# A change to a kernel

A Trainium2 kernel in Tile. Each change is traced through the code before it is run; then its result is given, and at the end why.

## The inputs

From the reference program:

~~~python
D_MODEL = 1024
BATCH = 1
SEQ = 1024
DEPTH = 1
HEAD_DIM = 64
A_HEADS = 8
B_HEADS = 8
IDX_HEADS = 8
IDX_DIM = 64
DILATED_PATTERNS = ((128, 1), (512, 4), (2048, 16))
TOPK_MAX = 256
D_A = A_HEADS * HEAD_DIM
D_B = B_HEADS * HEAD_DIM
D_FF = ((8 * D_MODEL + 767) // 768) * 256
ROPE_THETA = 10000.0
RMS_EPS = 1e-6
BLOCK = 128
ATTN_SCALE = HEAD_DIM ** -0.5
IDX_SCALE = (IDX_DIM ** -0.5) * (IDX_HEADS ** -0.5)
IN_SPLITS = (D_A, D_A, D_A, D_B, HEAD_DIM, HEAD_DIM, IDX_HEADS * IDX_DIM, IDX_DIM, IDX_HEADS, D_MODEL, D_MODEL)
IN_OFFSETS = tuple(int(o) for o in np.cumsum(IN_SPLITS)[:-1])
D_IN = int(sum(IN_SPLITS))
MLA_HEADS = 4
MLA_NOPE = 128
MLA_ROPE = 64
MLA_V = 128
Q_LORA = D_MODEL // 4
KV_LORA = D_MODEL // 8
MLA_QK = MLA_NOPE + MLA_ROPE
MLA_WIDTH = MLA_HEADS * MLA_V
DIFF_HEADS = 4
DIFF_D = 64
DIFF_V = 2 * DIFF_D
DIFF_QK_WIDTH = DIFF_HEADS * 2 * DIFF_D
DIFF_WIDTH = DIFF_HEADS * DIFF_V
MIX_WIDTH = MLA_WIDTH + DIFF_WIDTH
D_FF_2 = 4 * D_MODEL
def setup_inputs(seed=0):
    out = dict(first_inputs(seed))
    for name, value in second_inputs(seed + 1).items():
        if name != "x":
            out[name + "_2"] = value
    return out
def setup_inputs(seed=0):
    import zlib
    import numpy as np
    out = dict(_drawn_inputs(seed))
    spreads = {}
    factors = {'norm_mix': 4.861,
     'norm_ffn': 2.951,
     'attn_norm_w_2': 2.816,
     'q_a_norm_w_2': 8.0,
     'kv_a_norm_w_2': 8.0,
     'mla_q_norm_w_2': 8.0,
     'mla_k_norm_w_2': 8.0,
     'diff_q_norm_w_2': 5.674,
     'diff_k_norm_w_2': 6.226,
     'diff_out_norm_w_2': 41.178,
     'mlp_norm_w_2': 9.195}
    for name, (base, spread) in spreads.items():
        noise = np.random.default_rng([zlib.crc32(name.encode()), seed]).standard_normal(out[name].shape)
        drawn = base * np.exp(spread * noise) if base else spread * noise
        out[name] = __import__('jax').numpy.asarray(drawn.astype(out[name].dtype))
    for name, factor in factors.items():
        out[name] = (out[name] * factor).astype(out[name].dtype)
    return out
~~~

## The kernel

This version passes the check below. Parts that the changes do not touch are left out, as marked.

~~~python
import math
from contextlib import ExitStack
import numpy as np
import concourse.bass as bass
import concourse.tile as tile
from concourse import mybir
from concourse.masks import make_identity
F32 = mybir.dt.float32
F32R = mybir.dt.float32r
BF16 = mybir.dt.bfloat16
I32 = mybir.dt.int32
AF = mybir.ActivationFunctionType
ALU = mybir.AluOpType
AX = mybir.AxisListType
P = 128
T = 1024
NT = T // P
D = 1024
KD = D // P
# ... lines 20 to 22 left out
D_FF = 2816
D_FF2 = 4096
TOPK = 256
IDX_SCALE = (64 ** -0.5) * (8 ** -0.5)
MLA_SCALE = 192 ** -0.5
LAM_INIT = 0.8 - 0.6 * math.exp(0.0)
# ... lines 29 to 35 stand in the diff
    k, n = w.shape
    kc = k // P
    per = max(1, KD // kc)
    nc_ = n // P
    b = w.reshape(kc, P, nc_ // per, per, P).transpose(2, 1, 3, 0, 4)
    return np.ascontiguousarray(b.reshape(nc_ // per, P, per * kc * P))
def _down_tiles(w, groups):
    out = []
    for c0, n in groups:
        out.append(_tiles(w[c0 * P:(c0 + n) * P]))
# ... lines 46 to 52 left out
def _rope_cols(base, heads, width=HD, off=0, group=4):
    cols = []
    for g in range(heads // group):
        for half in range(2):
            for f in range(32):
                for h in range(group):
                    cols.append(base + (g * group + h) * width + off + half * 32 + f)
# ... lines 60 to 71 left out
def _constants():
# ... lines 73 to 82 left out
    mult = ((dist <= 128).astype(int) + ((dist % 4 == 0) & (dist <= 512))
            + ((dist % 16 == 0) & (dist <= 2048)))
    mult = np.where(dist >= 0, mult, 0)
    c["amask"] = np.where(mult > 0, 8.0 * np.log(np.maximum(mult, 1)), NEG).astype(f32)
    c["tri"] = np.where(np.arange(P)[None, :] <= p, 0.0, NEG).astype(f32)
# ... lines 88 to 105 left out
def prepare(inp):
# ... lines 107 to 110 left out
    pair = np.arange(32)
# ... lines 112 to 119 left out
    o["w_va"] = _v_tiles(w[:, 1024:1536])
# ... lines 121 to 135 left out
    rope = _rope_cols(0, 4, width=192, off=128)
# ... lines 137 to 162 left out
class Core:
    def __init__(self, ctx, tc):
        self.tc, self.nc, self.ctx = tc, tc.nc, ctx
        self.const = ctx.enter_context(tc.tile_pool(name="const", bufs=1))
        self.wpool = ctx.enter_context(tc.tile_pool(name="wpool", bufs=3))
        self.small = ctx.enter_context(tc.tile_pool(name="small", bufs=2))
        self.dram = ctx.enter_context(tc.tile_pool(name="dscr", bufs=1, space=bass.MemoryType.DRAM))
        self.psum_ctx = None
        self.banks(g=2, t=2, o=2)
# ... lines 172 to 176 left out
    def load_const(self, src, shape, name, dtype=F32):
# ... lines 178 to 180 left out
    def banks(self, **tags):
        if self.psum_ctx is not None:
            self.psum_ctx.close()
        self.psum_ctx = ExitStack()
        self.ctx.callback(self.psum_ctx.close)
        self.nbufs = tags
        self.psum = self.psum_ctx.enter_context(
            self.tc.tile_pool(name="psum", bufs=1, space=bass.MemoryType.PSUM))
    def g(self):
        return self.psum.tile([P, T], F32, name="g", tag="g", bufs=self.nbufs["g"])
    def bank(self, tag):
        return self.psum.tile([P, 512], F32, name=tag, tag=tag, bufs=self.nbufs[tag])
    def load_w(self, src, n=T):
# ... lines 194 to 201 left out
    def split(self, hi, lo, src, scale=None, eng=None):
        nc = self.nc
        if scale is None:
            nc.scalar.activation(hi, src, AF.Copy)
            (eng or nc.vector).tensor_sub(lo, src, hi.bitcast(F32))
        else:
            nc.scalar.activation(hi, src, AF.Copy, scale=scale)
            nc.vector.scalar_tensor_tensor(lo, src, scale, hi.bitcast(F32),
                                           op0=ALU.mult, op1=ALU.subtract)
    def gemm_steps(self, ps, terms, m=P, halves=(0, 1)):
        nc = self.nc
        last = len(terms) - 1
        for k, (wh, wl, xh, xl) in enumerate(terms):
# ... lines 215 to 223 left out
    def gemm(self, ps, terms, m=P):
        for _ in self.gemm_steps(ps, terms, m):
            pass
    def manual_pe(self):
        return self.tc.manual_schedule(engines={mybir.EngineType.PE})
    def chunk(self, src, xs):
        ps = self.g()
        for _ in self.chunk_steps(ps, src, xs):
            pass
        return ps
    def chunk_steps(self, ps, src, xs):
        hi, lo = self.load_w(src) if isinstance(src, bass.AP) else src
        return self.gemm_steps(ps, [(hi[:, k * P:(k + 1) * P], lo[:, k * P:(k + 1) * P], *xs[k])
                                    for k in range(KD)])
    def v_block(self, src, blk, xs):
        nc = self.nc
        ws = [self.load_w(src[blk * 2 + kh]) for kh in range(2)]
        for half in range(2):
            ps = self.g()
            for i in range(4):
                o = ps[:, i * 256:(i + 1) * 256]
                tk = slice((half * 4 + i) * P, (half * 4 + i + 1) * P)
                for k in range(KD):
                    hi, lo = ws[k // 4]
                    c = slice((k % 4) * 256, (k % 4 + 1) * 256)
                    xh, xl = xs[k]
                    nc.tensor.matmul(o, xh[:, tk], hi[:, c], start=(k == 0), stop=False)
                    nc.tensor.matmul(o, xl[:, tk], hi[:, c], start=False, stop=False)
                    nc.tensor.matmul(o, xh[:, tk], lo[:, c], start=False, stop=(k == KD - 1))
            yield half, ps
    def rsqrt_cols(self, out, src, scale):
        nc = self.nc
        n = src.shape[-1]
        v = self.small.tile([P, n], F32, name="rs_v", tag="rs_v")
        a = self.small.tile([P, n], F32, name="rs_a", tag="rs_a")
        nc.vector.tensor_scalar(v, src, scale, EPS, op0=ALU.mult, op1=ALU.add)
# ... lines 260 to 263 left out
        nc.vector.tensor_scalar(a, a, -0.5, 1.5, op0=ALU.mult, op1=ALU.add)
        nc.vector.tensor_mul(out, out, a)
    def col_sums(self, acc):
        ps = self.bank("t")
# ... lines 268 to 271 left out
    def row_sums(self, terms, m, pool):
        nc = self.nc
        row = pool.tile([4, T], F32, name="row", tag="row", bufs=1)
        for n in range(2):
            s = slice(n * 512, n * 512 + 512)
            ps = self.bank("o")
            for i, (sel, sq, rows) in enumerate(terms):
                nc.tensor.matmul(ps[:m], sel[:rows], sq[:rows, s], start=(i == 0),
                                 stop=(i == len(terms) - 1))
            nc.scalar.activation(row[:m, s], ps[:m], AF.Copy)
        out = self.bank("t")
# ... lines 283 to 286 left out
    def spread(self, cols, m=P, tag="o"):
        for n in range(2):
            ps = self.bank(tag)
            for i in range(4):
                self.nc.tensor.transpose(ps[:m, i * P:(i + 1) * P], cols(4 * n + i), self.ident)
            yield slice(n * 512, n * 512 + 512), ps[:m]
    def norm_rows(self, acc, rbc, scale, name):
        nc = self.nc
        rn = self.small.tile([P, NT], F32, name=name, tag=name, bufs=1)
        self.rsqrt_cols(rn, self.col_sums(acc), scale)
        for s, ps in self.spread(lambda t: rn[:, t:t + 1].to_broadcast([P, P])):
            nc.scalar.activation(rbc[:, s], ps, AF.Copy)
# ... lines 299 to 312 stand in the diff
            hi = pool.tile([P, T], F32R, name="sp_hi", tag=tag)
            lo = pool.tile([P, T], F32R, name="sp_lo", tag=tag)
            self.split(hi[:m], lo[:m], o[:m], scale=scale[i], eng=eng)
            nc.sync.dma_start(scr[i * m:(i + 1) * m, :], hi[:m].bitcast(F32))
            nc.sync.dma_start(scr[(2 + i) * m:(3 + i) * m, :], lo[:m].bitcast(F32))
    def load(self, view, pool, tag, bufs=None, n=T):
        t = pool.tile([P, T], F32R, name=tag, tag=tag, bufs=bufs)
        self.nc.sync.dma_start(t[:, :n].bitcast(F32), view)
        return t
    def load_twice(self, view, pool, tag, bufs=None):
        t = pool.tile([P, T], F32R, name=tag, tag=tag, bufs=bufs)
        self.nc.sync.dma_start(t[:64].bitcast(F32), view)
        self.nc.sync.dma_start(t[64:].bitcast(F32), view)
        return t
    def scores(self, s, w, t, terms):
        nc = self.nc
        for n0 in range(0, w, 512):
            n1 = min(n0 + 512, w)
            for i, (q, k) in enumerate(terms):
                nc.tensor.matmul(s[:, n0:n1], q[:, t * P:(t + 1) * P], k[:, n0:n1],
# ... lines 333 to 344 stand in the diff
        for b in range(2):
            for q in range(2):
                c = b * 256 + q * P
                nc.tensor.transpose(ps[:, c:c + P], tiles[q][:, (kb + b) * P:(kb + b + 1) * P],
                                    self.ident)
        hi = pool.tile([P, 512], F32R, name="pt_hi", tag="pth", bufs=3)
        lo = pool.tile([P, 512], F32R, name="pt_lo", tag="ptl", bufs=3)
        self.split(hi, lo, ps)
        return hi, lo
    def weighted(self, oc, tiles, nkb, vh, vl, pool):
        nc = self.nc
        for g in range(nkb // 2):
            hi, lo = self.transposed(tiles, 2 * g, pool)
            for b in range(2):
                c = slice(b * 256, b * 256 + 256)
                kb = 2 * g + b
                nc.tensor.matmul(oc, vh(kb), hi[:, c], start=(kb == 0), stop=False)
                if vl is not None:
                    nc.tensor.matmul(oc, vl(kb), hi[:, c], start=False, stop=False)
# ... lines 364 to 374 stand in the diff
                    tiles[pos][1]()
                    pos += 1
                last = n == len(job["groups"]) - 1
                waiting.append([group()] + ([job["done"]] if last else []))
                beyond = pos - sum(len(jobs[k]["scores"]) for k in range(i + 1))
                if pos < len(tiles) and beyond < ahead:
# ... lines 381 to 388 stand in the diff
        def scores(j, t):
            def emit():
                if "ops" not in state:
# ... lines 392 to 403 stand in the diff
            def emit():
                v = state["ops"][3]
                hi, lo = self.transposed([state[2 * j], state[2 * j + 1]], 2 * g, pool)
                def products():
                    if j % 2 == 0 and g == 0:
                        state["o"] = self.bank("o")
# ... lines 410 to 418 left out
        def done(j):
            def emit():
                if j % 2 == 0:
                    return
                cs = slice((j - 1) * 256, (j + 1) * 256)
                o = state["o"]
                half = pool.tile([P, 512], F32, name="half", tag="half", bufs=2)
# ... lines 426 to 435 stand in the diff
                for j in range(NT // 2)]
    def finish_pair(self, y, den, hi, lo, pool):
        nc = self.nc
        di = self.small.tile([P, NT, 2], F32, name="dinv", tag="dinv")
        nc.vector.reciprocal(di, den)
# ... lines 441 to 448 stand in the diff
        ts = sorted(sc)
        n = len(ts)
        mk = lambda name, dt: self.small.tile([P, n], dt, name=name, tag=name, bufs=1)
        u, cand, x, thr, ge = (mk(nm, I32) for nm in ("tk_u", "tk_c", "tk_x", "tk_t", "tk_g"))
        cnt, need = mk("tk_n", F32), mk("tk_m", F32)
        sign = -(1 << 31)
# ... lines 455 to 458 left out
        def count(op):
            for i, t in reversed(list(enumerate(ts))):
# ... lines 461 to 463 left out
                if t >= 5:
                    nc.vector.tensor_scalar(junk[:, :w], sc[t], lim, None, op0=op)
                    nc.scalar.activation(junk[:, :w], junk[:, :w], AF.Copy, accum_out=cnt[:, i:i + 1])
                else:
                    nc.vector.tensor_scalar(junk[:, :w], sc[t], lim, None, op0=op, op1=ALU.add,
                                            accum_out=cnt[:, i:i + 1])
        for b in range(31, -1, -1):
            nc.vector.tensor_scalar(cand, u, (1 << b) if b < 31 else sign, None, op0=ALU.bitwise_or)
            threshold(cand)
            count(ALU.is_ge)
            nc.vector.tensor_scalar(ge, cnt, float(TOPK), None, op0=ALU.is_ge)
            nc.vector.copy_predicated(u, ge, cand)
            yield
        threshold(u)
        count(ALU.is_gt)
        nc.vector.tensor_scalar(need, cnt, -1.0, float(TOPK), op0=ALU.mult, op1=ALU.add)
        for i, t in enumerate(ts):
# ... lines 481 to 484 left out
            nc.vector.tensor_scalar(eq[:, :w], sc[t], lim, None, op0=ALU.is_equal)
            nc.vector.tensor_tensor_scan(run[:, :w], self.one.to_broadcast([P, w]), eq[:, :w], 0.0,
                                         op0=ALU.mult, op1=ALU.add)
            nc.vector.scalar_tensor_tensor(run[:, :w], run[:, :w], need[:, i:i + 1], eq[:, :w],
                                           op0=ALU.is_le, op1=ALU.mult)
            nc.vector.scalar_tensor_tensor(eq[:, :w], sc[t], lim, run[:, :w],
                                           op0=ALU.is_gt, op1=ALU.add)
            nc.vector.tensor_scalar(masks[t], eq[:, :w], -1.0, -NEG, op0=ALU.add, op1=ALU.mult)
            yield
    def add_down(self, src, groups, x_res, act_fn, done=None):
        base = 0
        for gi, (c0, n) in enumerate(groups):
            acts = [act_fn(c0 + i) for i in range(n)]
            per = KD // n
            for q in range(n):
                hi, lo = self.load_w(src[base + q])
                for j in range(per):
# ... lines 502 to 507 left out
                    if done is not None and gi == len(groups) - 1:
                        done(oc)
            base += n
def build(tc, I, out, dump=None, stop=99):
    dump = dump or (lambda name, ap: None)
    nc = tc.nc
    with ExitStack() as top:
        K = Core(top, tc)
        first_w = K.load_w(I["w_in"][0])
        vec = {n: K.load_const(I[n], I[n].shape, n) for n in
               ("norm_mix", "norm_ffn", "norm_final", "attn_norm_w_2", "mlp_norm_w_2",
                "q_a_norm_w_2", "kv_a_norm_w_2", "diff_out_norm_w_2", "gq", "gk", "gkr", "gdq", "gdk",
                "sel4", "hcol", "selk", "sel2", "tri")}
        tri = vec["tri"]
        def dscr(shape, name):
            return K.dram.tile(list(shape), F32, name=name)
        def pool(stack, name, bufs=1, side="left"):
            return stack.enter_context(tc.tile_pool(name=name, bufs=bufs, side=side))
        scr = {n: [dscr([512, T], f"{n}{g}") for g in range(2)] for n in ("qi", "qa", "ka", "qb")}
        scr_kx = dscr([256, T], "kx")
        scr_v = dscr([8, P, NT * P], "va")
        scr_ga = dscr([KD, P, T], "ga")
        scr_gb = dscr([KD, P, T], "gb")
        def head(name, h):
            return scr[name][h // 4].rearrange("(r h) t -> h r t", h=4)[h % 4]
        def kxhead(i):
            return scr_kx.rearrange("(r h) t -> h r t", h=2)[i]
        keep = ExitStack()
        mpool = pool(keep, "mask")
# ... lines 537 to 544 stand in the diff
                x = wk.tile([P, T], F32, name="x", tag="t")
                nc.sync.dma_start(x, I["xT"][k])
                h = up.tile([P, T], F32R, name=f"uh{k}")
                l = up.tile([P, T], F32R, name=f"ul{k}")
                K.split(h, l, x, scale=vec["norm_mix"][:, k:k + 1])
                if k == 0:
# ... lines 551 to 555 left out
                xs.append((h, l))
            win = I["w_in"]
            ps_kx = K.chunk(first_w, xs)
            rbc = up.tile([P, T], F32, name="rbc")
            rn = K.norm_rows(acc, rbc, 1.0 / D, "rn1")
            cr = up.tile([P, T], F32, name="cr")
            sr = up.tile([P, T], F32, name="sr")
            c2 = wk.tile([P, T], F32, name="c2", tag="t")
            s2 = wk.tile([P, T], F32, name="s2", tag="t")
# ... lines 565 to 587 stand in the diff
                    t = t4 * 4 + i
                    nc.tensor.transpose(pt[:, i * 72:(i + 1) * 72], vw[:72, t * P:(t + 1) * P],
                                        K.ident[:72, :72])
                pv = pt[:, :288].rearrange("p (t c) -> p t c", c=72)
                ts4 = slice(t4 * 4, t4 * 4 + 4)
                K.split(vb[:, ts4, :64], vb[:, ts4, 64:], pv[:, :, :64])
# ... lines 594 to 621 stand in the diff
                    K.split(vst[:, :, i, :64], vst[:, :, i, 64:], src, scale=rn[:, t:t + 1])
# ... lines 623 to 639 stand in the diff
            for t in range(FIRST_IDX_TILE):
# ... lines 641 to 680 stand in the diff
              for c in range(4)]
        yb = [(yp.tile([P, T], F32R, name=f"ybh{c}"), yp.tile([P, T], F32R, name=f"ybl{c}"))
              for c in range(4)]
        with ExitStack() as ph:
            ap = pool(ph, "att1")
            st = pool(ph, "str1", 2)
            pp = pool(ph, "pr1", 4)
            am = ap.tile([P, 1920], F32, name="am")
            nc.sync.dma_start(am, I["amask"])
            shared = {}
            def head_jobs(which, h):
                c, i = h // 2, h % 2
                def load():
                    if which == 0:
                        return (K.load(head("qa", h), st, "q"), K.load_twice(head("ka", h)[:64], st, "khh"),
                                K.load_twice(head("ka", h)[64:], st, "kll"), K.load(scr_v[h], st, "v"))
                    if "k" not in shared:
                        shared["k"] = (K.load_twice(kxhead(0)[:64], st, "khh"),
                                       K.load_twice(kxhead(0)[64:], st, "kll"))
                    return (K.load(head("qb", h), st, "q"), *shared["k"], vb.rearrange("p t d -> p (t d)"))
# ... lines 701 to 706 left out
                den = lambda: lazy("den", lambda: K.small.tile([P, NT, 2], F32, name="den", tag="den"))
                after = (lambda: K.finish_pair(y(), den(), *(ya if which == 0 else yb)[c], pp)) if i else None
                mask = (lambda t: am[:, 896 - P * t:896 + P]) if which == 0 else (lambda t: bmask[t])
                return K.causal_jobs(load, mask, y, 64 * i, den, pp, after)
            with K.manual_pe():
# ... lines 712 to 714 left out
        keep.close()
        if stop <= 2:
            yab.close()
            return
        K.banks(g=2, t=2, o=2)
        mst = ExitStack()
        mp = pool(mst, "merge")
        mg = []
        with ExitStack() as ph:
            wk = pool(ph, "wk2", 2)
            for c2 in range(KD // 2):
                wa = K.load_w(I["w_up_a"][c2])
                wb = K.load_w(I["w_up_b"][c2])
                for j in range(2):
                    c = 2 * c2 + j
                    parts = []
                    for w, ys, sg in ((wa, ya, scr_ga), (wb, yb, scr_gb)):
# ... lines 732 to 735 left out
                        gt = wk.tile([P, T], F32, name="gt", tag="gt", bufs=3)
                        nc.sync.dma_start(gt, sg[c])
                        nc.vector.tensor_mul(gt, ps, gt)
                        parts.append(gt)
# ... lines 740 to 743 left out
                    K.split(h, l, m)
                    mg.append((h, l))
            dump("mg5", mg[5][0].bitcast(F32))
        yab.close()
        x1s = ExitStack()
        xp = pool(x1s, "x1", side="right")
        x1 = [xp.tile([P, T], F32, name=f"x1_{c}") for c in range(KD)]
        us = ExitStack()
        up = pool(us, "u2", side="right")
        def normed_input(ph, c, gcol, acc, wk):
# ... lines 754 to 764 left out
        xs = []
# ... lines 766 to 779 left out
        with ExitStack() as ph:
            hp = pool(ph, "act", 6)
# ... lines 782 to 815 left out
        with ExitStack() as ph:
            up = pool(ph, "u3")
            early = ExitStack()
# ... lines 819 to 823 left out
            xs = []
# ... lines 825 to 890 left out
            win = I["w2_in"]
# ... lines 892 to 980 left out
            for t in range(NT):
# ... lines 982 to 986 left out
                vst = wk.tile([P, 4, 2, P], F32R, name="vst", tag="t")
                K.split(vst[:, :, 0], vst[:, :, 1], ps.rearrange("p (h d) -> p h d", d=P),
                        scale=rkv[:, t:t + 1])
                nc.sync.dma_start(scr_vm.rearrange("h p t c -> p h t c")[:, :, t],
                                  vst.rearrange("p h l d -> p h (l d)").bitcast(F32))
            whq, wlq = K.load_w(I["w2_uq"][0])
            whr, wlr = K.load_w(I["w2_uqr"], 512)
            nc.sync.dma_start(cos, I["cos"])
            nc.sync.dma_start(sin, I["sin"])
            terms = []
            for h in range(4):
# ... lines 998 to 1000 left out
                two_parts(scr_qn[h], ps, scale=vec["gq"][:, 0:1])
                sq = wk.tile([P, T], F32, name="sqn", tag="kn", bufs=4)
                nc.scalar.activation(sq, ps, AF.Square)
                terms.append((vec["hcol"][:, h * 4:(h + 1) * 4], sq, P))
            pr = []
            for z in range(2):
# ... lines 1007 to 1009 left out
                pr.append(ps)
                terms.append((vec["sel4"], squared(ps), P))
            o1, o2 = K.rope(pr[0], pr[1], cos, cos, sin, sin, wk, "t")
            K.spill_parts(scr_qr, o1, o2, wk, "t", scale=(vec["gq"][:, 1:2], vec["gq"][:, 2:3]))
            f = rest_cols("fqr", K.row_sums(terms, 4, wk), rq, 1.0 / 192, width=4)
            nc.vector.tensor_scalar(fq.rearrange("p t h -> p (t h)"), f, MLA_SCALE, None, op0=ALU.mult)
            for i, (dst, gn) in enumerate(((scr_dq, "gdq"), (scr_dk, "gdk"))):
                for h in range(4):
                    ps = K.chunk(win[4 + 4 * i + h], xs)
                    raw = wk.tile([P, T], F32, name="draw", tag="t")
                    nc.scalar.activation(raw, ps, AF.Copy, scale=vec[gn])
# ... lines 1021 to 1027 left out
                    two_parts(dst[h].rearrange("(l p) t -> l p t", l=2), raw)
            for blk in range(2):
                for half, ps in K.v_block(I["w2_dv"], blk, xs):
                    for i in range(4):
                        t = half * 4 + i
                        vst = wk.tile([P, 2, 2, P], F32R, name="vsd", tag="t")
                        K.split(vst[:, :, 0], vst[:, :, 1],
                                ps[:, i * 256:(i + 1) * 256].rearrange("p (h d) -> p h d", d=P),
                                scale=rt[:, t:t + 1])
                        nc.sync.dma_start(
                            scr_vd.rearrange("h p t c -> p h t c")[:, blk * 2:blk * 2 + 2, t],
                            vst.rearrange("p h l d -> p h (l d)").bitcast(F32))
        if stop <= 5:
            cs.close()
            return
        K.banks(g=2, t=3, o=1)
        os_ = ExitStack()
        op = pool(os_, "o2", side="right")
        ot = [op.tile([P, T], F32, name=f"ot{c}") for c in range(8)]
        with ExitStack() as ph:
            st = pool(ph, "str2", 2)
            pp = pool(ph, "pr2", 4)
            for h in range(4):
                qh, ql = (K.load(scr_qn[h][i], st, f"q{i}") for i in range(2))
                kh, kl = (K.load(scr_kn[h][i], st, f"k{i}") for i in range(2))
                qr = K.load(scr_qr.rearrange("(r h) t -> h r t", h=4)[h], st, "q2")
                krv = scr_kr[h // 2].rearrange("(r h) t -> h r t", h=2)[h % 2]
                khh, kll = K.load_twice(krv[:64], st, "k2"), K.load_twice(krv[64:], st, "k3")
                v = st.tile([P, NT, 2, P], F32R, name="v", tag="v")
                nc.sync.dma_start(v.rearrange("p t l d -> p (t l d)").bitcast(F32),
                                  scr_vm[h].rearrange("p t c -> p (t c)"))
                den = K.small.tile([P, NT], F32, name="denm", tag="den")
                for j in range(4):
                    probs = []
                    for t in (2 * j, 2 * j + 1):
# ... lines 1063 to 1069 stand in the diff
                        nc.scalar.activation(pr, s, AF.Exp, bias=nm, scale=fq[:, t, h:h + 1],
                                             accum_out=den[:, t:t + 1])
                        probs.append(pr)
                    if j % 2 == 0:
                        o = K.bank("o")
                    K.weighted(o[:, (j % 2) * 256:(j % 2) * 256 + 256], probs, NT,
                               lambda kb: v[:, kb, 0], lambda kb: v[:, kb, 1], pp)
                    if j % 2 == 1:
                        di = K.small.tile([P, 4], F32, name="di", tag="di")
                        t0 = 2 * j - 2
                        nc.vector.reciprocal(di, den[:, t0:t0 + 4])
                        bt = K.bank("t")
# ... lines 1082 to 1085 left out
                        nc.scalar.activation(bs, bt, AF.Copy)
                        nc.vector.tensor_mul(ot[h][:, t0 * P:(t0 + 4) * P], o, bs)
            dump("om1", ot[1])
        with ExitStack() as ph:
            st = pool(ph, "str3", 2)
            pp = pool(ph, "pr3", 4)
            for h in range(4):
                qs, khh, kll = [], [], []
                for m in range(2):
                    qs.append(K.load(scr_dq[h].rearrange("(r h) t -> h r t", h=2)[m], st, f"q{m}"))
                    kv = scr_dk[h].rearrange("(r h) t -> h r t", h=2)[m]
                    khh.append(K.load_twice(kv[:64], st, f"kh{m}"))
                    kll.append(K.load_twice(kv[64:], st, f"kl{m}"))
# ... lines 1099 to 1103 left out
                nc.sync.dma_start(gs, bass.AP(tensor=flat.tensor, offset=flat.offset + 127,
# ... lines 1105 to 1107 left out
                den = K.small.tile([P, 2, NT], F32, name="dend", tag="den")
                for j in range(4):
                    probs = []
                    for t in (2 * j, 2 * j + 1):
                        ps = []
                        for m in range(2):
                            s = K.g()
                            K.scores(s, T, t, [(qs[m], khh[m]), (qs[m], kll[m])])
                            pr = pp.tile([P, T], F32, name="pr", tag="pr", bufs=8)
                            K.masked_exp(pr, s, T, gs[:, 896 - P * t:1920 - P * t], den[:, m, t:t + 1])
                            ps.append(pr)
                        cf = K.small.tile([P, 1], F32, name="cf", tag="cf", bufs=4)
                        nc.vector.reciprocal(cf, den[:, 1, t:t + 1])
                        nc.vector.tensor_scalar(cf, cf, den[:, 0, t:t + 1], nlam, op0=ALU.mult, op1=ALU.mult)
                        nc.vector.scalar_tensor_tensor(ps[0], ps[1], cf, ps[0], op0=ALU.mult, op1=ALU.add)
                        probs.append(ps[0])
                    if j % 2 == 0:
                        o = K.bank("o")
                    K.weighted(o[:, (j % 2) * 256:(j % 2) * 256 + 256], probs, NT,
                               lambda kb: v[:, kb, 0], lambda kb: v[:, kb, 1], pp)
                    if j % 2 == 1:
                        s = slice((j - 1) * 256, (j + 1) * 256)
                        nc.scalar.activation(od[:, s], o, AF.Copy)
                        nc.scalar.activation(osq[:, s], o, AF.Square)
                di = K.small.tile([P, NT], F32, name="di", tag="did")
                dv = K.small.tile([P, NT], F32, name="dv", tag="dvd")
                nc.vector.reciprocal(di, den[:, 0])
                nc.vector.tensor_mul(dv, K.row_sums([(K.one, osq, P)], 1, pp), di)
                nc.vector.tensor_mul(dv, dv, di)
                fo = K.small.tile([P, NT], F32, name="fo", tag="fo")
                K.rsqrt_cols(fo, dv, 1.0 / 128)
                nc.vector.tensor_mul(fo, fo, di)
                nc.vector.tensor_scalar(fo, fo, 1.0 - LAM_INIT, None, op0=ALU.mult)
                for s, bc in K.spread(lambda t: fo[:, t:t + 1].to_broadcast([P, P]), tag="t"):
                    nc.vector.scalar_tensor_tensor(ot[4 + h][:, s], od[:, s], vec["diff_out_norm_w_2"],
# ... lines 1143 to 1148 left out
        K.banks(g=2, t=2, o=2)
        x1s, us = ExitStack(), ExitStack()
        xs = []
        with ExitStack() as ph:
            hp = pool(ph, "oparts")
# ... lines 1154 to 1162 left out
            up = pool(us, "u4", side="right")
# ... lines 1164 to 1173 left out
        with ExitStack() as ph:
            hp = pool(ph, "act2", 6)
# ... lines 1176 to 1210 left out
~~~

## The check

Each version is built for the chip and then run in the instruction-level simulator with its race detector on. The run must end, and the outputs must be finite and agree with the reference within bounds. A version can fail by a data race, a semaphore race, a deadlock, NaN or inf, wrong values, a read of memory that it has not written, or a refusal by the build. The simulator fills memory that was never written with NaN and refuses most reads of bytes that still belong to an earlier tile. Tile gives a tile its slot at its first write; tiles of one tag take their slots in the order in which the code first writes them, while other ready work may be reordered; a deadlock over slots is found when the kernel is built.

## Change 1, to the kernel above

~~~diff
--- before.py
+++ after.py
@@ -29,7 +29,11 @@
 FF_GROUPS = [(g * 4, min(4, D_FF // P - g * 4)) for g in range((D_FF // P + 3) // 4)]
 FF2_GROUPS = [(g * 4, 4) for g in range(D_FF2 // P // 4)]
 FIRST_IDX_TILE = 2
-LAG = 300
+SKIP = 48
+NGB = 0
+PRE = 5
+MS = lambda nc: nc.gpsimd
+YD = lambda h, j: True
 def _tiles(w, cols=None):
     if cols is not None:
         w = w[:, cols]
@@ -299,14 +303,13 @@
         return rn
     def rope(self, a, b, ca, cb, sa, sb, pool, tag, m=P):
         nc = self.nc
-        t = [pool.tile([P, T], F32, name=f"rope{i}", tag=tag) for i in range(4)]
-        nc.vector.tensor_mul(t[0][:m], a, ca)
-        nc.vector.tensor_mul(t[1][:m], b, sb)
-        nc.vector.tensor_mul(t[2][:m], b, cb)
-        nc.vector.tensor_mul(t[3][:m], a, sa)
-        nc.gpsimd.tensor_sub(t[0][:m], t[0][:m], t[1][:m])
-        nc.gpsimd.tensor_add(t[2][:m], t[2][:m], t[3][:m])
-        return t[0], t[2]
+        t = []
+        for i, (x, f) in enumerate(((a, ca), (a, sa), (b, sb), (b, cb))):
+            t.append(pool.tile([P, T], F32, name=f"rope{i}", tag=tag))
+            nc.vector.tensor_mul(t[i][:m], x, f)
+        nc.gpsimd.tensor_sub(t[0][:m], t[0][:m], t[2][:m])
+        nc.gpsimd.tensor_add(t[1][:m], t[1][:m], t[3][:m])
+        return t[0], t[1]
     def spill_parts(self, scr, o1, o2, pool, tag, m=P, scale=(None, None), eng=None):
         nc = self.nc
         for i, o in enumerate((o1, o2)):
@@ -333,12 +336,10 @@
                                  start=(i == 0), stop=(i == len(terms) - 1))
     def masked_exp(self, pr, s, w, mask, den):
         nc = self.nc
-        m = self.small.tile([P, 1], F32, name="mx", tag="mx", bufs=4)
-        nm = self.small.tile([P, 1], F32, name="nmx", tag="nmx", bufs=4)
-        nc.vector.tensor_tensor_reduce(out=pr[:, :w], in0=s[:, :w], in1=mask, scale=0.125,
-                                       scalar=-3e38, op0=ALU.add, op1=ALU.max, accum_out=m)
-        nc.vector.tensor_scalar(nm, m, -1.0, None, op0=ALU.mult)
-        nc.scalar.activation(pr[:, :w], pr[:, :w], AF.Exp, bias=nm, accum_out=den)
+        nm = self.small.tile([P, 1], F32, name="nmx", tag="nmx", bufs=5)
+        nc.vector.tensor_tensor_reduce(out=pr[:, :w], in0=s[:, :w], in1=mask, scale=-0.125,
+                                       scalar=3e38, op0=ALU.add, op1=ALU.min, accum_out=nm)
+        nc.scalar.activation(pr[:, :w], pr[:, :w], AF.Exp, bias=nm, scale=-1.0, accum_out=den)
     def transposed(self, tiles, kb, pool):
         nc = self.nc
         ps = self.bank("t")
@@ -364,11 +365,25 @@
                 nc.tensor.matmul(oc, vh(kb), lo[:, c], start=False, stop=(kb == nkb - 1))
     def pipeline(self, jobs, ahead=6, lag=2, fill=lambda: None):
         tiles = [(i, f) for i, job in enumerate(jobs) for f in job["scores"]]
-        pos, waiting = 0, []
+        pos, waiting, later, count = 0, [], [], 0
+        def advance(gen):
+            delay = next(gen, None)
+            if delay is not None:
+                later.append((count + delay, gen))
         def flush(keep):
             while len(waiting) > keep:
                 for f in waiting.pop(0):
-                    f()
+                    gen = f()
+                    if gen is not None:
+                        advance(gen)
+        def due(everything=False):
+            for item in list(later):
+                if everything or item[0] <= count:
+                    later.remove(item)
+                    advance(item[1])
+        while pos < min(PRE, len(tiles)):
+            tiles[pos][1]()
+            pos += 1
         for i, job in enumerate(jobs):
             for n, group in enumerate(job["groups"]):
                 while pos < len(tiles) and tiles[pos][0] <= i:
@@ -381,8 +396,12 @@
                     tiles[pos][1]()
                     pos += 1
                 flush(lag)
+                count += 1
+                due()
                 fill()
         flush(0)
+        while later:
+            due(True)
     def causal_jobs(self, load, mask, y, row0, den, pool, after=None):
         nc = self.nc
         state = {}
@@ -392,12 +411,23 @@
                     state["ops"] = load()
                 q, khh, kll, _ = state["ops"]
                 w, w2 = P * (t + 1), 256 * (j + 1)
-                s = self.g()
-                self.scores(s, w2, t, [(q, khh), (q, kll)])
+                mk, dn = mask(t), den()[:, t, row0 // 64:row0 // 64 + 1]
                 pr = pool.tile([P, T], F32, name="pr", tag="pr", bufs=8)
                 if w < w2:
-                    nc.gpsimd.memset(pr[:, w:w2], 0.0)
-                self.masked_exp(pr, s, w, mask(t), den()[:, t, row0 // 64:row0 // 64 + 1])
+                    MS(nc).memset(pr[:, w:w2], 0.0)
+                low = 3e38
+                for n0 in range(0, w2, 512):
+                    n1, n2 = min(n0 + 512, w2), min(n0 + 512, w)
+                    s = self.bank("s")
+                    for i, (a, b) in enumerate(((q, khh), (q, kll))):
+                        nc.tensor.matmul(s[:, :n1 - n0], a[:, t * P:(t + 1) * P], b[:, n0:n1],
+                                         start=(i == 0), stop=(i == 1))
+                    nm = self.small.tile([P, 1], F32, name="nmx", tag="nmx", bufs=5)
+                    nc.vector.tensor_tensor_reduce(out=pr[:, n0:n2], in0=s[:, :n2 - n0], in1=mk[:, n0:n2],
+                                                   scale=-0.125, scalar=low, op0=ALU.add, op1=ALU.min,
+                                                   accum_out=nm)
+                    low = nm
+                nc.scalar.activation(pr[:, :w], pr[:, :w], AF.Exp, bias=nm, scale=-1.0, accum_out=dn)
                 state[t] = pr
             return emit
         def group(j, g):
@@ -426,10 +456,13 @@
                 hv = half[row0:row0 + 64]
                 yv = y()[row0:row0 + 64, cs]
                 nc.scalar.activation(hv, o[64:128], AF.Copy)
-                nc.scalar.activation(yv, o[:64], AF.Copy)
-                nc.gpsimd.tensor_add(yv, yv, hv)
+                if YD(row0 // 64, j):
+                    nc.vector.tensor_add(yv, o[:64], hv)
+                else:
+                    nc.scalar.activation(yv, o[:64], AF.Copy)
+                    nc.gpsimd.tensor_add(yv, yv, hv)
                 if j == NT // 2 - 1 and after is not None:
-                    after()
+                    return after()
             return emit
         return [{"scores": [scores(j, 2 * j), scores(j, 2 * j + 1)],
                  "groups": [group(j, g) for g in range(j + 1)], "done": done(j)}
@@ -441,8 +474,10 @@
         ex = pool.tile([P, NT, 2, 64], F32, name="dexp", tag="yn", bufs=2)
         nc.gpsimd.tensor_copy(ex, di.unsqueeze(3).to_broadcast([P, NT, 2, 64]))
         yn = pool.tile([P, T], F32, name="yn", tag="yn", bufs=2)
+        yield 5
         for s, ps in self.spread(lambda t: ex[:, t].rearrange("p a b -> p (a b)"), tag="t"):
             nc.vector.tensor_mul(yn[:, s], y[:, s], ps)
+            yield 2
         self.split(hi, lo, yn, eng=nc.gpsimd)
     def topk_steps(self, sc, tri, masks, pool):
         nc = self.nc
@@ -537,8 +572,10 @@
         bmask = [mpool.tile([P, P * (t + 1)], BF16, name=f"bm{t}") for t in range(NT)]
         vb = mpool.tile([P, NT, P], F32R, name="vb")
         with ExitStack() as ph:
+            ep = pool(ph, "idx1")
             up = pool(ph, "u1")
-            wk = pool(ph, "wk1", 5)
+            early = ExitStack()
+            wk = pool(early, "wk1", 4)
             xs = []
             acc = wk.tile([P, T], F32, name="acc", tag="t")
             for k in range(KD):
@@ -565,23 +602,27 @@
             for t, n in ((c2, "cos2"), (s2, "sin2"), (cr, "cos"), (sr, "sin")):
                 nc.sync.dma_start(t, I[n])
                 nc.vector.tensor_mul(t, t, rbc)
+            def pair_steps(c, sname, g):
+                a, b = K.g(), K.g()
+                yield from K.chunk_steps(a, win[c], xs)
+                yield from K.chunk_steps(b, win[c + 1], xs)
+                o1, o2 = K.rope(a, b, cr, cr, sr, sr, wk, "r")
+                K.spill_parts(scr[sname][g], o1, o2, wk, "t", eng=None if sname == "qi" else nc.gpsimd)
             def pair(c, sname, g):
-                a = K.chunk(win[c], xs)
-                b = K.chunk(win[c + 1], xs)
-                o1, o2 = K.rope(a, b, cr, cr, sr, sr, wk, "t")
-                K.spill_parts(scr[sname][g], o1, o2, wk, "t", eng=None if sname == "qi" else nc.gpsimd)
+                for _ in pair_steps(c, sname, g):
+                    pass
             ps = ps_kx
-            o1, o2 = K.rope(ps[:64], ps[64:], c2[:64], c2[64:], s2[:64], s2[64:], wk, "t", m=64)
+            o1, o2 = K.rope(ps[:64], ps[64:], c2[:64], c2[64:], s2[:64], s2[64:], wk, "r", m=64)
             K.spill_parts(scr_kx, o1, o2, wk, "t", m=64)
-            kihh = K.load_twice(kxhead(1)[:64], up, "kihh")
-            kill = K.load_twice(kxhead(1)[64:], up, "kill")
+            kihh = K.load_twice(kxhead(1)[:64], ep, "kihh")
+            kill = K.load_twice(kxhead(1)[64:], ep, "kill")
             hi, lo = K.load_w(I["w_vw"], KD * 72)
             ps = K.g()
             K.gemm(ps, [(hi[:, k * 72:(k + 1) * 72], lo[:, k * 72:(k + 1) * 72], *xs[k])
                         for k in range(KD)], m=72)
             vw = wk.tile([P, T], F32, name="vw", tag="t")
             nc.vector.tensor_mul(vw[:72], ps[:72], rbc[:72])
-            wi = up.tile([P, NT, 8], F32, name="wi")
+            wi = ep.tile([P, NT, 8], F32, name="wi")
             for t4 in range(2):
                 pt = K.bank("t")
                 for i in range(4):
@@ -594,28 +635,34 @@
                 nc.vector.tensor_scalar(wi[:, ts4], pv[:, :, 64:], IDX_SCALE, None, op0=ALU.mult)
             dump("vb", vb.bitcast(F32))
             dump("wi", wi)
-            for g in range(2):
-                pair(1 + 2 * g, "qi", g)
-            sc = {t: up.tile([P, P * (t + 1)], F32, name=f"sc{t}") for t in range(FIRST_IDX_TILE, NT)}
-            def idx_head(h):
-                q = K.load(head("qi", h), wk, "qis", bufs=2)
-                for t in sorted(sc):
-                    for n0 in range(0, P * (t + 1), 512):
-                        w = min(512, P * (t + 1) - n0)
-                        s = K.bank("o")
-                        for i, k in enumerate((kihh, kill)):
-                            nc.tensor.matmul(s[:, :max(w, 256)], q[:, t * P:(t + 1) * P],
-                                             k[:, n0:n0 + max(w, 256)], start=(i == 0), stop=(i == 1))
-                        r = wk.tile([P, 512], F32, name="relu", tag="relu", bufs=2)
-                        nc.scalar.activation(r[:, :w], s[:, :w], AF.Relu)
-                        d = sc[t][:, n0:n0 + w]
-                        if h == 0:
-                            nc.vector.tensor_scalar(d, r[:, :w], wi[:, t, h:h + 1], None, op0=ALU.mult)
-                        else:
-                            nc.vector.scalar_tensor_tensor(d, r[:, :w], wi[:, t, h:h + 1], d,
-                                                           op0=ALU.mult, op1=ALU.add)
+            sc = {t: ep.tile([P, P * (t + 1)], F32, name=f"sc{t}") for t in range(FIRST_IDX_TILE, NT)}
+            def idx_pieces(heads):
+                count = 0
+                for h in heads:
+                    q = K.load(head("qi", h), wk, "qis", bufs=2)
+                    for t in sorted(sc):
+                        for n0 in range(0, P * (t + 1), 512):
+                            w = min(512, P * (t + 1) - n0)
+                            s = K.bank("ot"[count % 2])
+                            count += 1
+                            for i, k in enumerate((kihh, kill)):
+                                nc.tensor.matmul(s[:, :max(w, 256)], q[:, t * P:(t + 1) * P],
+                                                 k[:, n0:n0 + max(w, 256)], start=(i == 0), stop=(i == 1))
+                            r = wk.tile([P, 512], F32, name="relu", tag="relu", bufs=2)
+                            nc.scalar.activation(r[:, :w], s[:, :w], AF.Relu)
+                            d = sc[t][:, n0:n0 + w]
+                            if h == 0:
+                                nc.vector.tensor_scalar(d, r[:, :w], wi[:, t, h:h + 1], None, op0=ALU.mult)
+                            else:
+                                nc.vector.scalar_tensor_tensor(d, r[:, :w], wi[:, t, h:h + 1], d,
+                                                               op0=ALU.mult, op1=ALU.add)
+                            yield
+            def weave(steps, pieces, every, skip=0):
+                for i, _ in enumerate(steps):
+                    if i >= skip and i % every == 0:
+                        next(pieces, None)
             def value_half(blk, half, ps):
-                vst = wk.tile([P, 4, 4, P], F32R, name="vst", tag="vst", bufs=1)
+                vst = wk.tile([P, 4, 4, P], F32R, name="vst", tag="vst", bufs=2)
                 for i in range(4):
                     t = half * 4 + i
                     src = ps[:, i * 256:(i + 1) * 256].rearrange("p (h d) -> p h d", d=64)
@@ -623,17 +670,28 @@
                 for h in range(4):
                     nc.sync.dma_start(scr_v[blk * 4 + h][:, half * 512:(half + 1) * 512],
                                       vst[:, h].rearrange("p t d -> p (t d)").bitcast(F32))
-            def gate(c, dst):
+            def gate(c, dst, eng):
                 ps = K.chunk(win[c], xs)
                 gt = wk.tile([P, T], F32, name="gt", tag="t")
-                nc.scalar.activation(gt, ps, AF.Copy)
-                nc.gpsimd.tensor_mul(gt, gt, rbc)
+                if eng is nc.vector:
+                    nc.vector.tensor_mul(gt, ps, rbc)
+                else:
+                    nc.scalar.activation(gt, ps, AF.Copy)
+                    nc.gpsimd.tensor_mul(gt, gt, rbc)
                 nc.scalar.activation(gt, gt, AF.Sigmoid)
                 nc.sync.dma_start(dst, gt)
-            for h in range(8):
-                idx_head(h)
-            for g in range(2):
-                pair(5 + 2 * g, "qa", g)
+            with K.manual_pe():
+                pair(1, "qi", 0)
+                pieces = idx_pieces(range(4))
+                weave(pair_steps(3, "qi", 1), pieces, 3, SKIP)
+                weave(pair_steps(5, "qa", 0), pieces, 3)
+                for _ in pieces:
+                    pass
+                pieces = idx_pieces(range(4, 8))
+                weave(pair_steps(7, "qa", 1), pieces, 3)
+                weave(pair_steps(9, "ka", 0), pieces, 3)
+                for _ in pieces:
+                    pass
             for t in sc:
                 nc.vector.tensor_add(sc[t][:, t * P:], sc[t][:, t * P:], tri)
             dump("sc7", sc[7])
@@ -641,40 +699,28 @@
                 if t:
                     nc.gpsimd.memset(bmask[t][:, :t * P], 0.0)
                 nc.vector.tensor_copy(bmask[t][:, t * P:], tri)
-            steps = K.topk_steps(sc, tri, bmask, wk)
-            def step(n=1):
-                for _ in range(n):
-                    next(steps, None)
-            hp = lambda: tc.high_priority(offset=LAG)
+            steps = K.topk_steps(sc, tri, bmask, ep)
+            early.close()
+            wk = pool(ph, "wk1b", 4)
+            pair(11, "ka", 1)
             for g in range(2):
-                with hp():
-                    pair(9 + 2 * g, "ka", g)
-                step(2)
+                pair(13 + 2 * g, "qb", g)
+            for c in range(KD):
+                gate(17 + c, scr_ga[c], nc.gpsimd)
+            for c in range(NGB):
+                gate(25 + c, scr_gb[c], nc.vector)
             for blk in range(2):
-                it = K.v_block(I["w_va"], blk, xs)
-                for _ in range(2):
-                    with hp():
-                        half, ps = next(it)
-                        value_half(blk, half, ps)
-                    step()
-            for c in range(KD):
-                with hp():
-                    gate(17 + c, scr_ga[c])
-                step()
-            for c in range(KD):
-                with hp():
-                    gate(25 + c, scr_gb[c])
-                step()
-            for g in range(2):
-                with hp():
-                    pair(13 + 2 * g, "qb", g)
-                step(3)
-            step(20)
+                for half, ps in K.v_block(I["w_va"], blk, xs):
+                    value_half(blk, half, ps)
+            for c in range(NGB, KD):
+                gate(25 + c, scr_gb[c], nc.vector)
+            for _ in steps:
+                pass
             dump("bm7", bmask[7])
         if stop <= 1:
             keep.close()
             return
-        K.banks(g=2, t=3, o=1)
+        K.banks(s=3, t=3, o=2)
         yab = ExitStack()
         yp = pool(yab, "yab", side="right")
         ya = [(yp.tile([P, T], F32R, name=f"yah{c}"), yp.tile([P, T], F32R, name=f"yal{c}"))
@@ -1063,7 +1109,7 @@
                         s = K.g()
                         K.scores(s, T, t, [(qh, kh), (qh, kl), (ql, kh), (qr, khh), (qr, kll)])
                         m = K.small.tile([P, 1], F32, name="mx", tag="mx", bufs=4)
-                        nm = K.small.tile([P, 1], F32, name="nmx", tag="nmx", bufs=4)
+                        nm = K.small.tile([P, 1], F32, name="nmx", tag="nmx", bufs=5)
                         nc.vector.tensor_reduce(m, s, axis=AX.X, op=ALU.max)
                         nc.vector.tensor_scalar(nm, m, fq[:, t, h:h + 1], -1.0, op0=ALU.mult, op1=ALU.mult)
                         pr = pp.tile([P, T], F32, name="pr", tag="pr")
~~~

### Trace

1. The diff, hunk by hunk.
- Constants: `LAG` goes; `SKIP=48`, `NGB=0`, `PRE=5`, `MS`, `YD` arrive.
- `rope`: product order and returned tiles change.
- `masked_exp`: negated min form, `nmx` bufs 5.
- `pipeline`: `PRE` tiles up front, plus delayed generators in `later`.
- `causal_jobs`: scores go in 512-column pieces through PSUM tag `s`, chained by `low = nm`; `done` adds on VectorE and returns `after()`.
- `finish_pair`: becomes a generator.
- Phase 1: pools `ep`, `up`, `wk1` (4, in `early`), then `wk1b` (4); rope tag `r`; `wi`, `kihh`, `kill`, `sc` and top-k scratch in `ep`; index pieces woven into pairs under `manual_pe`; `vst` bufs 2; gates choose an engine; top-k is traced last.
- Banks become `s=3,t=3,o=2`. The MLA `nmx` gets bufs 5.

2. `rope`. The list gives t0=a·ca, t1=a·sa, t2=b·sb, t3=b·cb. Then `t[0]-t[2]` = a·ca−b·sb and `t[1]+t[3]` = a·sa+b·cb, the old pair of results. Could a call with its tables in the same tag run short of slots? The old order freed the cosine table after three products; the new order frees the sine table after three (t1, t2 are its last readers when sa and sb are one tile). The peak is equal, and in phase 1 the tag `r` is separate anyway.

3. `masked_exp`. `scale=-0.125`, min: pr = −(s+mask)/8 and nm = −max. Exp receives `scale=-1.0` and bias nm, so x−max. The initial 3e38 loses to any real value. Correct sign throughout.

4. Score pieces. t=0: w=128, w2=256; one piece, n1=256, n2=128. t=4: w=640, w2=768; pieces 0..512 and 512..768 with n2=640. t=7: 512+512. Can a piece be empty? w ≥ w2−128 and w2−n0 ≥ 256, so n2−n0 ≥ 128. The mask is `am[:, 896-128t:896+128]`, w wide, or `bmask[t]`, also w wide. The memset covers w..w2; pieces cover 0..w, so transposes read no unwritten column.

5. `scalar=low`, where low is the previous `nm`. Is a [P,1] operand legal there? It is fp32 in SBUF, the kind of pointer scalar the Trainium skill describes on the VectorE scalar operands page; the scale stays an immediate. The skill does not describe this builder's argument, so this stays a modest risk. The chained minimum is right: the last nm is the minimum over all pieces and is what Exp reads. The same-engine dependence of piece 2 on piece 1 is ordered by Tile's semaphores.

6. PSUM. `s` 3 + `t` 3 + `o` 2 = 8 banks. Does anything in the phase still ask for `g`? The printed head jobs use `s`, `t`, `o`; `finish_pair` uses `tag="t"`. Later phases reopen with `g=2`. A [P,512] fp32 tile is one bank, and each matmul writes at most 512 columns.

7. `pipeline` and `pr` (8 slots). PE is in program order, so a score that finds no free `s` bank, because `pr` writes wait for a slot freed by a later transpose, would lock. After `PRE`, pos=5; job 0 owns 2, so beyond=3. A tile is added only while `beyond < ahead`; with the default 6, live tiles are 2+6=8. The last group's transposes precede the added tile. At job 1's start its two tiles are already out. No cycle; the call's own arguments (712 to 714) are left out but untouched.

8. Generators. `gen = f()` gives None from an ordinary `done`, and the generator from the last one of a pair. What `products` returns is in left-out lines; printed code shows it only being called. First advance: reciprocal, copy to `ex`, stop at `yield 5`; then two `yield 2`, then the split: nine groups. A pair has 2·(1+2+3+4)=20 groups, so two finishes never overlap in `yn`'s two slots (`ex`, `yn`). The tail is emptied by `while later: due(True)`, so every `ya`/`yb` is written.

9. Does the delay hurt y? The next head's `done(1)` comes 3 groups later and first writes the next y before the old y's readers are emitted. Its slot count is left out (pool default 4). Even with one slot, the write waits only on the transposes at +5 and +7; PE needs just the second `o` bank before then, freed by the old `done(3)`. No cycle. `den` is read in the first advance, at the old place.

10. `nc.vector.tensor_add(yv, o[:64], hv)`: one PSUM input at partition 0 and one SBUF input at row0. The quadrant rule and the hang condition concern two SBUF inputs, so neither applies. ACT writes `hv` first, and the add reads it.

11. Phase 1 order. `pair(1,"qi",0)` is fully traced, spills included, before `idx_pieces(range(4))` loads heads 0..3 from group 0. `weave(pair_steps(3...))` exhausts its steps, so group 1 is spilled before heads 4..7. Pieces per head: 1+1+2+2+2+2=10; each remainder is drained before `tri` is added. `h == 0` initialises every `sc` range, and head 0 is first. Widest read is `k[:, 512:1024]`, inside T.

12. Slots there. `g` 2×2 banks, `o` 2, `t` 2: 8. In PE order a, pieces, b, then the next a; the next a waits on rope's products, whose `r` slots are freed by earlier spills. A piece's bank is freed by Relu, whose two slots are freed by VectorE. Nothing waits on later PE work.

13. Closing `early`. Are wk1 tiles used afterwards? `acc`, `c2`, `s2`, `vw`, `qis`, `relu` are finished; `rbc`, `cr`, `sr` live in `up`; `wi`, `sc` in `ep`. The nested functions see the rebound `wk`. `ep` sits below; growing a lower pool later is how `sc` entered `up` before.

14. Top-k scratch in `ep`, bufs 1. `junk`, `eq`, `run` are made in left-out lines; `eq` and `run` live together, so one shared default tag would lock. That cannot be settled from print. The generator itself runs to exhaustion, and each bmask is written before attention reads it.

15. Space. Printed work tags were 20+8+4+8=40 KiB; now wk1 16+16+8+4=44, wk1b 16+16+16=48. Growth is at most 8 KiB less any saving in scratch copies; the total needs left-out lines and cannot be formed.

16. Gates: `tensor_mul(gt, ps, rbc)` has one PSUM input, legal. `NGB=0` makes the first loop empty and the last cover 0..7, so all of `scr_gb` is written once. `vst` with two slots only relaxes a wait.

17. Weighing. No fault is established. The riskiest new access is the pointer `scalar=low`, with the value supplied by the preceding `accum_out=nm`; next are the unseen scratch tags and SBUF total. The forecast is a pass.

Verdict before the run: it passes the check (chance of passing: 80 in 100).

### Result

The version passed the check.

## Why change 1 passed

A near version deadlocked:

~~~text
DeadlockException: Deadlock detected!
Tile g_425 (needed by I-433, InstMatmult from kernel.py::218) is waiting for a slot of tag 'g' (without tag= or offset=, a tile's tag is its name) of pool 'psum' (bufs=2); all of that tag's slots are held by g_222, g_349.
Tile w_raw_791 (needed by I-792, InstDMACopy from kernel.py::196) is waiting for a slot of tag 'wr' of pool 'wpool' (bufs=2); all of that tag's slots are held by w_raw_559, w_raw_613.
Tile w_hi_561 (needed by I-563, InstActivation from kernel.py::199) is waiting for a slot of tag 'wh' of pool 'wpool' (bufs=2); all of that tag's slots are held by w_hi_429, w_hi_483.
[cut]
~~~

From that version to this one (the hunks that bear on the fault; 9 others are left out):

~~~diff
--- before.py
+++ after.py
@@ -554,5 +575,6 @@
             ep = pool(ph, "idx1")
             up = pool(ph, "u1")
-            wk = pool(ph, "wk1", 4)
+            early = ExitStack()
+            wk = pool(early, "wk1", 4)
             xs = []
             acc = wk.tile([P, T], F32, name="acc", tag="t")
@@ -591,5 +613,5 @@
                     pass
             ps = ps_kx
-            o1, o2 = K.rope(ps[:64], ps[64:], c2[:64], c2[64:], s2[:64], s2[64:], wk, "t", m=64)
+            o1, o2 = K.rope(ps[:64], ps[64:], c2[:64], c2[64:], s2[:64], s2[64:], wk, "r", m=64)
             K.spill_parts(scr_kx, o1, o2, wk, "t", m=64)
             kihh = K.load_twice(kxhead(1)[:64], ep, "kihh")
~~~

The narrowest place is the first rope of phase 1, on `ps_kx`. Its tables `c2` and `s2` are made in `wk` under `tag="t"`, and `wk1` now has 4 slots per tag by default. The near version also put rope's products under `"t"`. The two tables hold two slots, and `a·ca` and `a·sa` fill the other two. The third product, `b·sb`, needs a fifth slot. `s2` is read by that very product and `c2` by the fourth, so neither table can be freed.

The passing line is `K.rope(ps[:64], ps[64:], c2[:64], c2[64:], s2[:64], s2[64:], wk, "r", m=64)`. Four products fill the four slots of `r`, both tables are released, and the spill then has `t` to itself.

The message fits. Rope still has to read `ps_kx`, likely g_222. `vw`, a later tile of `t`, cannot be written, so its PSUM source, likely g_349, stays held too. g_425, likely the next pair's, then waits and the weight loads back up behind it. The printed part does not name `t`; the rest is cut.

The old kernel also used `"t"`, with 5 slots: its third product, `b·cb`, took the fifth and freed `c2` for the fourth. The deciding rule comes from the code's slot counts and Tile's slot behaviour.

On a chip. No chip run of this version is shown, and a pass in the simulator leaves that open.

The trace in hindsight. The forecast was right. Step 2 decided it: it asked whether a table in the products' own tag could run short and closed with "in phase 1 the tag `r` is separate anyway". It did not count the near case, five tiles against the four slots of `wk1`, and step 17 ranked `scalar=low` as riskier.

The result settles the doubts about `scalar=low`, the SBUF total of step 15 and the scratch tags of step 14, as far as build and simulator go. Steps 7, 8, 9, 14 and 15 rested partly on left-out lines.

To carry over. When a change lowers a pool's `bufs` or reorders a helper's products, count for each tag, at every write, the inputs still to be read (by that very write too), the outputs already written and the one being written; inputs and products sharing a tag need a slot for each at the peak.
